# A change to a kernel

A Trainium2 kernel in raw Bass. Each change is traced through the code before it is run; then its result is given, and at the end why.

## The inputs

From the reference program:

~~~python
D_MODEL = 1024
BATCH = 1
SEQ = 512
DEPTH = 2
N_HEADS = D_MODEL // 128
HEAD_DIM = 64
ATTN_W = N_HEADS * 2 * HEAD_DIM
CONV_CH = D_MODEL
CONV_K = 31
D_FF = ((8 * D_MODEL // 3 + 255) // 256) * 256
NUM_BUCKETS = 32
MAX_DISTANCE = 128
Q_BLOCK = 128
N_BRANCH = 2
MIX_IN = 3 * ATTN_W + 2 * CONV_CH + N_BRANCH * D_MODEL
N_MOD = 9
EPS = 1e-6
kernel_name = "hybrid_diffattn_conformer_conv_macaron_adaln"
_drawn_inputs = setup_inputs
def setup_inputs(seed: int = 0) -> dict:
    key = jax.random.key(seed)
    ks = jax.random.split(key, 32)
    def nrm(k, shape, scale):
        return jax.random.normal(k, shape, jnp.float32) * scale
    def gain(k, shape):
        return 1.0 + 0.05 * jax.random.normal(k, shape, jnp.float32)
    L, D = DEPTH, D_MODEL
    return {
        "x": nrm(ks[0], (BATCH, SEQ, D), 1.0),
        "c": nrm(ks[1], (BATCH, D), 1.0),
        "ffn1_norm": gain(ks[2], (L, D)),
        "ffn1_w_in": nrm(ks[3], (L, D, 2 * D_FF), D ** -0.5),
        "ffn1_w_out": nrm(ks[4], (L, D_FF, D), D_FF ** -0.5),
        "mix_norm": gain(ks[5], (L, D)),
        "w_mix_in": nrm(ks[6], (L, D, MIX_IN), D ** -0.5),
        "lambda_q1": nrm(ks[7], (L, HEAD_DIM), 0.1),
        "lambda_k1": nrm(ks[8], (L, HEAD_DIM), 0.1),
        "lambda_q2": nrm(ks[9], (L, HEAD_DIM), 0.1),
        "lambda_k2": nrm(ks[10], (L, HEAD_DIM), 0.1),
        "subln_gain": gain(ks[11], (L, 2 * HEAD_DIM)),
        "w_attn_branch": nrm(ks[12], (L, ATTN_W, D), ATTN_W ** -0.5),
        "conv_dw": nrm(ks[13], (L, CONV_K, CONV_CH), CONV_K ** -0.5),
        "conv_dw_bias": nrm(ks[14], (L, CONV_CH), 0.02),
        "conv_ln_gain": gain(ks[15], (L, CONV_CH)),
        "conv_ln_bias": nrm(ks[16], (L, CONV_CH), 0.02),
        "w_conv_branch": nrm(ks[17], (L, CONV_CH, D), CONV_CH ** -0.5),
        "w_mix_out": nrm(ks[18], (L, D, D), D ** -0.5),
        "ffn2_norm": gain(ks[19], (L, D)),
        "ffn2_w_in": nrm(ks[20], (L, D, 2 * D_FF), D ** -0.5),
        "ffn2_w_out": nrm(ks[21], (L, D_FF, D), D_FF ** -0.5),
        "ada_w": nrm(ks[22], (L, D, N_MOD * D), 0.5 * D ** -0.5),
        "ada_b": nrm(ks[23], (L, N_MOD * D), 0.02),
        "rel_bias": nrm(ks[24], (N_HEADS, NUM_BUCKETS), 0.5),
        "final_norm": gain(ks[25], (D,)),
    }
def setup_inputs(seed=0):
    import zlib
    import numpy as np
    out = dict(_drawn_inputs(seed))
    spreads = {}
    factors = {'ffn1_norm': 5.051,
     'mix_norm': 4.316,
     'lambda_q1': 5.259,
     'lambda_k1': 59.56,
     'lambda_q2': 8.0,
     'lambda_k2': 8.0,
     'subln_gain': 6.356,
     'conv_dw_bias': 8.0,
     'conv_ln_gain': 6.245,
     'conv_ln_bias': 28.801,
     'ffn2_norm': 5.474}
    for name, (base, spread) in spreads.items():
        noise = np.random.default_rng([zlib.crc32(name.encode()), seed]).standard_normal(out[name].shape)
        drawn = base * np.exp(spread * noise) if base else spread * noise
        out[name] = __import__('jax').numpy.asarray(drawn.astype(out[name].dtype))
    for name, factor in factors.items():
        out[name] = (out[name] * factor).astype(out[name].dtype)
    return out
~~~

## The kernel

This version passes the check below. Parts that the changes do not touch are left out, as marked.

~~~python
import math
from contextlib import ExitStack
import numpy as np
import concourse.bass as bass
from concourse import mybir
from concourse.bass import ds
F32 = mybir.dt.float32
F32R = mybir.dt.float32r
ACT = mybir.ActivationFunctionType
ALU = mybir.AluOpType
P = 128
D = 1024
TOK = 512
DEPTH = 2
HEADS = D // 128
# ... lines 16 to 19 left out
BUCKETS = 32
# ... lines 21 to 23 left out
KT = D // P
FT = FF // P
QB = TOK // P
NMOD = 9
# ... lines 28 to 39 left out
    out, at = {}, 0
# ... lines 41 to 52 left out
UNITS = 3 * KT + HEADS + KT
UNIT_NORM = (0, KT, UNITS - KT)
UNIT_HEAD, UNIT_LN = 2 * KT, 2 * KT + HEADS
ZERO_FFN1, ZERO_CONV, ZERO_LN, ZERO_MO, ZERO_FFN2, ZEROS = 1, 2, 3, 4, 5, 5
LN_MEAN, LN_VAR = KT // 2 - 1, 5
LN_UNITS = {5: (0, 1), 6: (2, 3, 4), 7: (5, 6, 7)}
# ... lines 59 to 65 stand in the diff
    dist = (TOK - 1) - x
    n = np.maximum(dist, 0)
    exact = BUCKETS // 2
    nf = np.maximum(n, 1).astype(np.float32)
    large = exact + (np.log(nf / np.float32(exact)) / np.float32(math.log(MAXDIST / exact))
                     * np.float32(BUCKETS - exact)).astype(np.int32)
    large = np.minimum(large, BUCKETS - 1)
    bucket = np.where(n < exact, n, large)
    sel = np.zeros((BUCKETS + 1, x.size), np.float32)
    ok = dist >= 0
    sel[bucket[ok], x[ok]] = 1.0
    sel[BUCKETS, ~ok] = 1.0
    return sel
def build(nc, a, onehot, out):
    ctx = ExitStack()
    names = {}
    def sem(name):
        if name not in names:
            names[name] = ctx.enter_context(nc.semaphore(name))
        return names[name]
    place = [(nc.sbuf_base + 31) // 32 * 32]
    def at(name, shape, dt, offset=None):
        size = int(np.prod(shape[1:])) * 4
        if offset is None:
            offset = place[0]
            place[0] += (size + 31) // 32 * 32
        assert offset + size <= nc.sbuf_usable_end - 64, name
        return nc.alloc_sbuf_tensor_at(name, shape, dt, offset=offset)
    KB = 1024
    X = at("x_res", [P, KT, TOK], F32)
    h0 = place[0]
    HHI = at("h_hi", [P, KT, TOK], F32R)
    HLO = at("h_lo", [P, KT, TOK], F32R)
# ... lines 99 to 104 left out
    SSUM = at("running_sum", [P, TOK], F32)
    RSTD = at("rstd", [P, TOK], F32)
    T = [at(f"scaled{i}", [P, TOK], F32) for i in range(2)]
# ... lines 108 to 111 left out
    ACC = at("ada_acc", [P, D], F32)
# ... lines 113 to 117 left out
    ident = at("ident", [P, P], F32)
    invd = at("inv_d", [P, P], F32)
    PT = at("params", [P, DEPTH * PC], F32)
    PT2 = at("params2", [P, 2 * KT], F32)
    CA = at("c_act", [P, KT], F32)
    MODC = at("modulation", [P, DEPTH * NMOD * KT], F32)
    AC = at("norm_scale", [P, 3, KT], F32)
    GC = at("gates", [P, 3, KT], F32)
    CW = at("conv_taps", [P, DEPTH * HEADS, CK], F32)
# ... lines 127 to 132 stand in the diff
    subg = at("subln", [P, DEPTH], F32)
    mx = at("row_max", [P, 2, 2], F32)
    nmx = at("neg_row_max", [P, 2, 2], F32)
# ... lines 136 to 140 left out
    AOHI = at("ao_hi", [P, KT, TOK], F32R, r0)
    AOLO = at("ao_lo", [P, KT, TOK], F32R, r0 + 16 * KB)
    C = at("conv", [P, KT, TOK], F32, r0 + 32 * KB)
    CHI = at("conv_hi", [P, KT, TOK], F32R, r0 + 32 * KB)
    GA = at("gate_a", [P, KT, TOK], F32, r0 + 48 * KB)
    MHI = at("merged_hi", [P, KT, TOK], F32R, r0 + 48 * KB)
    MLO = HLO
# ... lines 148 to 151 left out
    OT = at("o_t", [P, TOK], F32, mr0)
    V = at("v", [P, QB, P], F32, ph + 6 * KB)
    WT = at("weights_t", [P, QB, TOK], F32, ph + 8 * KB)
    GB = at("gate_b", [P, KT, TOK], F32, ph)
# ... lines 156 to 159 left out
    Z = at("glu", [P, TOK + 32], F32, z0)
    CAB = [at(f"conv_part{i}", [P, TOK], F32, z0 + 2176 + 2 * KB * i) for i in range(2)]
    CP = at("conv_pool", [P, TOK], F32, z0 + 2176 + 4 * KB)
# ... lines 163 to 165 left out
    PV = [at(f"param_rows{l}", [P, P], F32, s0 + 512 * l) for l in range(DEPTH)]
    PV2 = at("param_rows2", [P, P], F32, s0 + 1024)
    OH = at("onehot_sb", [P, TOK + P], F32, s0 + 1536)
    TBR = at("table_rows", [P, BUCKETS], F32, s0 + 4096)
    TB = at("table_t", [P, HEADS], F32, s0 + 4224)
    TBX = at("table_wide", [P, HEADS, P], F32, s0 + 4256)
    LV = at("lambda_rows", [P, DEPTH, 4, HD], F32, s0 + 8352)
    ACC0 = at("ada_acc_first", [P, 2 * D], F32, h0 + 16 * KB)
    BR = [at(f"bias_row{i}", [P, TOK + P], F32, h0 + 8 * KB + 2560 * i) for i in range(2)]
    CWR = at("tap_rows", [P, DEPTH, D], F32, h0)
    YO = at("y_rows", [P, QB, D], F32, r0)
    bank = [ctx.enter_context(nc.psum_tensor(f"bank{i}", [P, TOK], F32)) for i in range(8)]
    G = bank[0:2]
    S = bank[2:4]
# ... lines 180 to 185 stand in the diff
        return view[:, ds(j * width, width)]
    X2, C2, GA2, GB2 = flat(X), flat(C), flat(GA), flat(GB)
    SHI2, SLO2, MHI2, MLO2 = flat(SHI), flat(SLO), flat(MHI), flat(MLO)
    AOHI2, AOLO2, CW2 = flat(AOHI), flat(AOLO), flat(CW)
    BD = nc.dram_tensor("bias_rows", [HEADS + 1, P * (TOK + P)], F32, kind="Internal")
# ... lines 191 to 204 left out
    def _(sp):
        def slab(pair, slot, src, n=8):
            sp.wait_ge(w_lo[slot], pair)
            sp.dma_start(raw[slot][:, 0:n, :], src).then_inc(w_raw[slot], 16)
# ... lines 209 to 212 left out
        for l in range(DEPTH):
# ... lines 214 to 216 left out
            for name, n in rows:
                sp.dma_start(PV[l][r:r + n, :], a[name][l, :].rearrange("(r c) -> r c", c=P)).then_inc(sem("rows_in"), 16)
# ... lines 219 to 249 left out
    def _(pool):
        for k in range(KT):
            pool.dma_start(ADA0[:, k, :], w_ada[:, k, 0:2 * D]).then_inc(sem(f"ada0_in{k}"), 16)
        pool.memset(ident[:, :], 0.0).then_inc(sem("ident0"), 1)
        pool.memset(invd[:, :], 1.0 / D).then_inc(sem("consts"), 1)
        pool.memset(eps[:, :], EPS).then_inc(sem("consts"), 1)
# ... lines 256 to 261 left out
        def carry_wait():
            pool.tensor_tensor(spare[:, 0:1], eps[:, 0:1], eps[:, 0:1], ALU.add)
# ... lines 264 to 268 left out
        def pool_taps(l, h):
            q = h + l * HEADS
            pool.wait_ge(sem("z_ready"), q + 1)
            pool.wait_ge(sem("c_ready"), q)
            pool.tensor_copy(tapw[:, :], CW2[:, ds(q * CK + DVE_TAPS, POOL_TAPS)]).then_inc(sem("tapw_ready"), 1)
            pool.wait_ge(sem("tapw_ready"), q + 1)
            carry_wait()
            for n in range(POOL_TAPS):
                t = DVE_TAPS + n
                tmp = tap_tmp[n % 2][:, :]
                dst = CP[:, :] if n == 0 else tmp
                pool.tensor_scalar(dst, Z[:, t:t + TOK], tapw[:, n:n + 1], 0.0, ALU.mult, ALU.add)\
                    .then_inc(sem("ptap_mul"), 1)
                if n == 0:
                    continue
                pool.wait_ge(sem("ptap_mul"), q * POOL_TAPS + (n + 1))
                if n > 1:
# ... lines 286 to 291 stand in the diff
        with pool.Fori(0, DEPTH) as l:
            with pool.Fori(0, CHUNKS_IN[0]) as g:
                ada_chunk(l, g + 2, l * NMOD + g)
            with pool.Fori(0, CHUNKS_OUT) as g:
                ada_chunk(l, g + (2 + CHUNKS_IN[0]), l * NMOD + CHUNK_SEQ["ffn1_out"] + g)
# ... lines 297 to 299 left out
            with pool.Fori(0, CHUNKS_IN[1]) as g:
                pool.wait_ge(acc_read[1], l * USES + USE0["mo"])
                ada_chunk(1, g, l * NMOD + CHUNK_SEQ["ffn2_in"] + g)
        for i in range(4):
            pool.wait_ge(sem(f"ada_in{i}"), DEPTH * NMOD * (KT // 4) * 16)
    @block.scalar
    def _(act):
        def w_hi_part(pair, slot, n=8):
            act.wait_ge(w_raw[slot], (pair + 1) * 16)
# ... lines 309 to 314 stand in the diff
        def unit_split(u, b, first, hi, func, scale, bias):
            act.wait_ge(sem("unit_t"), u + 1)
# ... lines 317 to 328 stand in the diff
            act.activation(SQ[:, :], tile(X2, j), ACT.Square).then_inc(sem("sq_ready"), 1)
        act.dma_start(PV2[KT:2 * KT, :], a["c"][0, :].rearrange("(r c) -> r c", c=P)).then_inc(sem("rows2_in"), 16)
        act.dma_start(PV2[0:KT, :], a["final_norm"].rearrange("(r c) -> r c", c=P)).then_inc(sem("rows2_in"), 16)
# ... lines 332 to 334 left out
        act.dma_start(OH[0:BUCKETS + 1, :], onehot).then_inc(sem("table_in"), 16)
        for l in range(DEPTH):
            for n, name in enumerate(("lambda_q1", "lambda_k1", "lambda_q2", "lambda_k2")):
                act.dma_start(LV[:, l, n, :], bass.AP(a[name].tensor, l * HD, [[0, P], [1, HD]]))\
                    .then_inc(sem("lambda_in"), 16)
        act.wait_ge(sem("pt_ready"), 1)
        act.activation(CA[:, :], PT2[:, KT:2 * KT], ACT.Silu).then_inc(sem("ca_ready"), 1)
        act.wait_ge(sem("consts"), 4)
        for j in range(KT):
            act.wait_ge(sem("xp_ready"), j + 1)
            act.activation(X[:, j, :], bank[2 + j % 2][:, :], ACT.Copy).then_inc(sem("x_ready"), 1)
# ... lines 346 to 348 left out
        for l in range(DEPTH):
            act.activation(CW2[:, l * HEADS * CK:(l + 1) * HEADS * CK], G[l][:, 0:HEADS * CK], ACT.Copy)\
# ... lines 351 to 353 left out
        for h in range(HEADS):
            act.wait_ge(sem("br_ready"), h + 1)
            if h >= 2:
# ... lines 357 to 364 stand in the diff
            if h == 0:
                act.dma_start(BD[HEADS, :].rearrange("(p x) -> p x", p=P), BR[0][:, :]).then_inc(sem("br_again"), 16)
        for i in range(2):
# ... lines 368 to 370 left out
        def load_bias_tile(h):
            src = BD[ds(h, 1), :]
            src = bass.AP(src.tensor, src.offset + (P - 1), [[TOK + P - 1, P], [1, TOK]])
            act.dma_start(BT[:, :], src).then_inc(sem("bt_in"), 16)
        load_bias_tile(0)
        with act.Fori(0, DEPTH) as l:
            for w in range(2):
                n_in, n_out = f"ffn{w + 1}_in", f"ffn{w + 1}_out"
                norm_units(l, 2 * w)
                with act.Fori(0, FT) as i:
# ... lines 381 to 384 left out
                    act.activation(T[0][:, :], G[0][:, :], ACT.Tanh, scale=0.5).then_inc(sem("g_tanh"), 1)
                    w_hi_part(p + 1, 1)
                    act.wait_ge(acc_read[1], u + 1)
                    act.activation(tile(SHI2, i), F[0][:, :], ACT.Copy).then_inc(sem("s_hi"), 1)
# ... lines 389 to 397 left out
                def weights(i, hh):
                    act.wait_ge(sem("t_ready"), hh * 4 + (QB - i))
                    act.activation(WT[:, 0:i + 1, i * P:(i + 1) * P],
                                   TP[i % 2][:, 0:(i + 1) * P].rearrange("p (j t) -> p j t", t=P),
                                   ACT.Copy).then_inc(sem("wt_ready"), 1)
                def head_output(hh):
                    act.wait_ge(sem("o_ready"), hh + 1)
                    act.activation(OT[:, :], O[:, :], ACT.Copy).then_inc(sem("o_copied"), 1)
                    act.activation(SQ[:, :], O[:, :], ACT.Square).then_inc(sem("o_read"), 1)
                def mix(h, first):
                    hh = l * HEADS + h
                    p = l * PAIRS + PAIR0["mix"] + h * 3
                    b = l * USES + USE0["mix"] + h * 3
                    def exps(i):
                        par, si, n = i % 2, hh * 4 + (QB - 1 - i), (i + 1) * P
                        act.wait_ge(sem("nmax_ready"), si + 1)
                        for m in range(2):
                            act.activation(PR[par][m][:, 0:n], PR[par][m][:, 0:n], ACT.Exp, bias=nmx[:, par, m:m + 1],
                                           accum_out=rsum[:, par, m:m + 1]).then_inc(sem("exp_done"), 1)
                    if not first:
                        weights(1, hh - 1)
                    w_hi_part(p + 1, 0)
                    act.activation(QT[:, :], G[0][:, :], ACT.Copy, scale=HD ** -0.5).then_inc(acc_read[0], 1)
                    if not first:
                        weights(0, hh - 1)
                        head_output(hh - 1)
                    w_hi_part(p + 1, 1)
                    act.activation(KTT[:, :], G[1][:, :], ACT.Copy).then_inc(acc_read[1], 1)
                    if not first:
                        root(l * AUXN + AUX_HEAD + h - 1, l * UNITS + UNIT_HEAD + h - 1, float(D // P))
# ... lines 428 to 435 stand in the diff
                    act.activation(T[1][:, :], G[1][:, :], ACT.Copy, scale=0.5).then_inc(acc_read[1], 1)
                    act.wait_ge(sem("vtp_ready"), hh + 1)
                    act.activation(V[:, :, :].rearrange("p j e -> p (j e)"), TP[0][:, :], ACT.Copy).then_inc(sem("v_ready"), 1)
                    exps(2)
                    weights(3, hh)
# ... lines 441 to 445 left out
                    weights(2, hh)
# ... lines 447 to 451 left out
                for j in range(KT):
# ... lines 453 to 458 left out
                    if j == 0:
                        weights(0, l * HEADS + HEADS - 1)
                        head_output(l * HEADS + HEADS - 1)
                        root(l * AUXN + AUX_HEAD + HEADS - 1, l * UNITS + UNIT_HEAD + HEADS - 1, float(D // P))
                    w_hi_part(p + 1, 1)
# ... lines 464 to 471 stand in the diff
                    if j in (LN_MEAN, LN_MEAN + 1):
                        for n in range(4 * (j - LN_MEAN), 4 * (j - LN_MEAN) + 4):
                            act.wait_ge(sem("xc_ready"), l * KT + n + 1)
                            act.wait_ge(sem("lnadd"), l * KT + n)
                            act.activation(SQ[:, :], C[:, n, :], ACT.Square).then_inc(sem("lnsq"), 1)
                    if j == LN_VAR:
                        root(l * AUXN + AUX_VAR, l * UNITS + UNIT_LN)
                    for n in LN_UNITS.get(j, ()):
                        unit_split(l * UNITS + UNIT_LN + n, n % 2, n == 0, CHI[:, n, :], ACT.Silu,
                                   PT[:, ds(l * PC + PC_LNG + n, 1)], PT[:, ds(l * PC + PC_LNB + n, 1)])
                with act.Fori(0, KT // 2) as i:
                    for t in range(2):
                        w_hi_part(l * PAIRS + PAIR0["brb"] + i + 1, t)
                        act.wait_ge(sem("merged"), l * KT + i * 2 + (t + 1))
                        act.activation(tile(MHI2, i * 2 + t), F[t][:, :], ACT.Copy).then_inc(sem("m_hi"), 1)
# ... lines 487 to 491 left out
        for j in range(KT):
            act.wait_ge(sem("unit_t"), DEPTH * UNITS + j + 1)
            if j >= 2:
                act.wait_ge(sem("yt_ready"), j - 1)
            act.activation(F[j % 2][:, :], T[j % 2][:, :], ACT.Identity, scale=PT2[:, j:j + 1]).then_inc(sem("fin"), 1)
        act.wait_ge(sem("bt_in"), 16 * (DEPTH * HEADS + 1))
    @block.vector
    def _(dve):
        def w_lo_part(pair, slot, n=8):
            dve.wait_ge(w_hi[slot], pair + 1)
            dve.tensor_tensor(wlo[slot][:, 0:n, :], raw[slot][:, 0:n, :], whi[slot][:, 0:n, :].bitcast(F32),
                              ALU.subtract).then_inc(w_lo[slot], 1)
        def clear_sum():
            dve.memset(SSUM[:, :], 0.0).then_inc(sem("ssum_clear"), 1)
        def sum_cleared(count):
            dve.wait_ge(sem("ssum_clear"), count)
        def reciprocal(aux, r):
            dve.wait_ge(sem("aux_read"), aux + 1)
            dve.reciprocal(RSTD[:, :], RSTD[:, :]).then_inc(sem("rstd_ready"), 1)
            dve.wait_ge(sem("rstd_ready"), r + 1)
# ... lines 512 to 517 stand in the diff
        def norm_units(l, k):
            reciprocal(l * AUXN + AUX_NORM[k], l * RSN + RS_NORM[k])
# ... lines 520 to 528 stand in the diff
                                     op0=ALU.mult, op1=ALU.add).then_inc(acc_read[t], 1)
        def add_square(n8, j):
            dve.wait_ge(sem("sq_ready"), n8 + j + 1)
            dve.wait_ge(sem("ssum_add"), n8 + j)
            dve.tensor_tensor(SSUM[:, :], SSUM[:, :], SQ[:, :], ALU.add).then_inc(sem("ssum_add"), 1)
        def ada_step(seq, k):
            n = seq * KT + k
            dve.wait_ge(sem(f"ada_in{k % 4}"), (seq * (KT // 4) + (k // 4 + 1)) * 16)
            if k == 0:
                dve.wait_ge(sem("mod_summed"), seq + 1)
                ins = dve.tensor_scalar(ACC[:, :], ada_raw[0][:, :], CA[:, 0:1], None, ALU.mult)
            else:
                dve.wait_ge(sem("ada_step"), n)
                ins = dve.scalar_tensor_tensor(out=ACC[:, :], in0=ada_raw[k % 4][:, :], scalar=CA[:, k:k + 1],
                                               in1=ACC[:, :], op0=ALU.mult, op1=ALU.add)
            ins.then_inc(sem("ada_step"), 1)
        def mod_rows(turn):
            dve.wait_ge(sem("mod_summed"), turn + 1)
            dve.wait_ge(sem("mod_turned"), turn)
            dve.tensor_copy(MR[0:64, :], O[0:64, :]).then_inc(sem("mod_copied"), 1)
        def mod_columns(layer, hc, rows, turn):
            dve.wait_ge(sem("mod_turned"), turn + 1)
            dve.tensor_tensor(MODC[:, ds(layer * (NMOD * KT) + hc * 4, rows * 4)], O[:, 0:rows * 4],
                              PT[:, ds(layer * PC + PC_ADA + hc * 4, rows * 4)], ALU.add).then_inc(sem("modc_ready"), 1)
        def scale_columns(l, k):
            return dve.scalar_tensor_tensor(out=AC[:, k, :], in0=MODC[:, ds(l * (NMOD * KT) + (3 * k + 1) * KT, KT)],
                                            scalar=1.0, in1=PT[:, ds(l * PC + PC_NORM[k], KT)], op0=ALU.add, op1=ALU.mult)
        def gate_columns(l, k):
            return dve.tensor_scalar(GC[:, k, :], MODC[:, ds(l * (NMOD * KT) + (3 * k + 2) * KT, KT)],
                                     0.5 if k == 1 else 0.25, None, ALU.mult)
# ... lines 559 to 568 stand in the diff
        dve.tensor_copy(TBX[0:BUCKETS + 1, :, :], TB[0:BUCKETS + 1, :].unsqueeze(2).to_broadcast([BUCKETS + 1, HEADS, P]))\
            .then_inc(sem("tbx_ready"), 1)
        acc = ACC0[:, :]
        dve.wait_ge(sem("ca_ready"), 1)
        for k in range(KT):
            add_square(0, k)
            dve.wait_ge(sem(f"ada0_in{k}"), 16)
            if k == 0:
                dve.tensor_scalar(acc, ADA0[:, 0, :], CA[:, 0:1], None, ALU.mult).then_inc(sem("ada0_step"), 1)
                continue
            dve.wait_ge(sem("ada0_step"), k)
            dve.scalar_tensor_tensor(out=acc, in0=ADA0[:, k, :], scalar=CA[:, k:k + 1], in1=acc,
                                     op0=ALU.mult, op1=ALU.add).then_inc(sem("ada0_step"), 1)
        dve.wait_ge(sem("lambda_in"), 16 * 4 * DEPTH)
        for l in range(DEPTH):
# ... lines 584 to 589 stand in the diff
            w_lo_part(0, s)
        dve.wait_ge(sem("lam_exps"), 1)
        for l in range(DEPTH):
            lam_init = 0.8 - 0.6 * math.exp(-0.3 * l)
            dve.scalar_tensor_tensor(out=nlam[:, l:l + 1], in0=lam_exp[:, 2 * l + 1:2 * l + 2], scalar=lam_init,
                                     in1=lam_exp[:, 2 * l:2 * l + 1], op0=ALU.subtract, op1=ALU.subtract)\
                .then_inc(sem("lam_ready"), 1)
            dve.tensor_scalar(subg[:, l:l + 1], PT[:, l * PC + PC_SUB:l * PC + PC_SUB + 1], 1.0 - lam_init, None,
                              ALU.mult).then_inc(sem("lam_ready"), 1)
        dve.wait_ge(sem("lam_ready"), 2 * DEPTH)
        with dve.Fori(0, DEPTH) as l:
            for w in range(2):
                n_in, n_out = f"ffn{w + 1}_in", f"ffn{w + 1}_out"
                if w == 0:
                    dve.wait_ge(sem("modc_ready"), l * NMOD + 1)
                    scale_columns(l, 0).then_inc(sem("ac_ready"), 1)
                norm_units(l, 2 * w)
                def ffn_tile(i, seq=0, steps=()):
# ... lines 608 to 612 left out
                    dve.scalar_tensor_tensor(out=T[1][:, :], in0=T[0][:, :], scalar=1.0, in1=G[0][:, :],
                                             op0=ALU.add, op1=ALU.mult).then_inc(acc_read[0], 1)
# ... lines 615 to 620 left out
                    dve.tensor_tensor(F[0][:, :], G[1][:, :], T[1][:, :], ALU.mult).then_inc(acc_read[1], 1)
# ... lines 622 to 638 left out
                if w == 0:
                    dve.wait_ge(sem("modc_ready"), l * NMOD + CHUNKS_IN[0] + 1)
# ... lines 641 to 666 left out
                dve.wait_ge(sem("modc_ready"), l * NMOD + CHUNKS_IN[0] + CHUNKS_OUT + 1)
# ... lines 668 to 675 left out
                def taps(h, lo, hi):
                    q = l * HEADS + h
                    for t in range(lo, hi):
# ... lines 679 to 684 stand in the diff
                            ins = dve.tensor_scalar(CAB[1][:, :], Z[:, 1:1 + TOK], wt, None, ALU.mult)
                        else:
                            dve.wait_ge(sem("tap_done"), q * DVE_TAPS + (t - 1))
# ... lines 688 to 705 stand in the diff
                    b = l * USES + USE0["mix"] + h * 3
                    uh = l * UNITS + UNIT_HEAD + h - 1
                    def conv(lo, hi):
                        if not first:
                            taps(h - 1, lo, hi)
                    def scores(i):
                        par, r, n = i % 2, QB - 1 - i, (i + 1) * P
                        si = hh * 4 + r
                        dve.wait_ge(sem("s_ready"), si + 1)
                        dve.wait_ge(sem("t_ready"), si - 1 if r >= 2 else hh * 4)
                        dve.memset(spare[:, 1:2], 0.0)
                        for m in range(2):
                            dve.tensor_tensor_reduce(PR[par][m][:, 0:n], S[m][:, 0:n], BT[:, TOK - n:TOK], 1.0, NEG,
                                                     ALU.add, ALU.max, mx[:, par, m:m + 1]).then_inc(sem("max_done"), 1)
                        dve.wait_ge(sem("max_done"), (si + 1) * 2)
                        dve.tensor_scalar(nmx[:, par, :], mx[:, par, :], -1.0, None, ALU.mult).then_inc(sem("nmax_ready"), 1)
                    def combine(i):
# ... lines 723 to 728 left out
                        dve.tensor_scalar(rlam[:, par:par + 1], rinv[:, par, 1:2], nlam[:, ds(l, 1)], None, ALU.mult)\
                            .then_inc(sem("comb"), 1)
                        dve.wait_ge(sem("comb"), si * 3 + 2)
                        dve.tensor_scalar(p1, p1, rlam[:, par:par + 1], None, ALU.mult).then_inc(sem("comb"), 1)
                        dve.wait_ge(sem("comb"), si * 3 + 3)
                        dve.scalar_tensor_tensor(out=p0, in0=p0, scalar=rinv[:, par, 0:1], in1=p1,
                                                 op0=ALU.mult, op1=ALU.add).then_inc(sem("w_ready"), 1)
                    conv(0, 5)
                    w_lo_part(p + 1, 0)
                    conv(5, 13)
                    w_lo_part(p + 1, 1)
# ... lines 740 to 751 stand in the diff
                    conv(16, 18)
# ... lines 753 to 769 stand in the diff
                with dve.Fori(1, HEADS) as h:
                    mix(h, False)
                dve.wait_ge(acc_read[1], l * USES + USE0["gb"])
                for j in range(KT):
                    p = l * PAIRS + PAIR0["gb"] + j
                    for t in range(2):
                        w_lo_part(p + 1, t)
                        if j >= KT // 2:
                            n = 2 * (j - KT // 2) + t
                            dve.scalar_tensor_tensor(out=GA[:, n, :], in0=GA[:, n, :], scalar=1.0, in1=G[t][:, :],
                                                     op0=ALU.add, op1=ALU.mult).then_inc(acc_read[t], 1)
                        if j == 0 and t == 0:
                            taps(HEADS - 1, 0, 4)
# ... lines 783 to 796 stand in the diff
                        sum_cleared(l * ZEROS + 1 + ZERO_LN)
                    if j in (LN_MEAN, LN_MEAN + 1):
                        n0 = 4 * (j - LN_MEAN)
                        for n in range(n0, n0 + 5):
                            if n < n0 + 4:
                                dve.tensor_tensor(C[:, n, :], C[:, n, :], F[1][:, :], ALU.subtract).then_inc(sem("xc_ready"), 1)
                            if n > n0:
                                dve.wait_ge(sem("lnsq"), l * KT + n)
                                dve.wait_ge(sem("lnadd"), l * KT + n - 1)
                                dve.tensor_tensor(SSUM[:, :], SSUM[:, :], SQ[:, :], ALU.add).then_inc(sem("lnadd"), 1)
# ... lines 807 to 809 left out
                    for n in (*units, None):
                        ul = l * UNITS + UNIT_LN
# ... lines 812 to 816 left out
                with dve.Fori(0, KT // 2) as i:
                    for t in range(2):
# ... lines 819 to 822 left out
                        dve.scalar_tensor_tensor(out=T[t][:, :], in0=tile(GB2, j), scalar=1.0, in1=G[t][:, :],
                                                 op0=ALU.add, op1=ALU.mult).then_inc(acc_read[t], 1)
                        dve.wait_ge(acc_read[t], l * USES + USE0["brb"] + i + 1)
                        dve.wait_ge(sem("m_lo"), l * KT + j)
                        dve.tensor_tensor(F[t][:, :], tile(GA2, j), T[t][:, :], ALU.add).then_inc(sem("merged"), 1)
# ... lines 828 to 839 left out
        for j in range(KT + 2):
            if j < KT:
                if j == 0:
                    dve.wait_ge(sem("unit_hi"), DEPTH * UNITS)
                if j >= 2:
                    dve.wait_ge(sem("fin"), j - 1)
                dve.tensor_tensor(T[j % 2][:, :], X[:, j, :], RSTD[:, :], ALU.mult).then_inc(sem("unit_t"), 1)
# ... lines 847 to 852 left out
    def _(pe):
        def slab(pair, slot, acc, hi, lo, k0=0, n=8, first=True, last=True, ready=None, at=()):
# ... lines 855 to 883 left out
        def mean(aux, src):
            pe.wait_ge(sem("aux_read"), aux)
            pe.matmul(AUX[:, :], invd[:, :], src, start=True, stop=True).then_inc(sem("aux_ready"), 1)
# ... lines 887 to 895 left out
        def mod_turn(turn, rows):
            pe.wait_ge(sem("mod_copied"), turn + 1)
            for q in range(4):
                mm = pe.matmul(O[:, q:4 * rows:4], MR[0:64, q * P:(q + 1) * P], ident[0:64, 0:rows], start=True, stop=True)
# ... lines 900 to 902 left out
        pe.transpose(O[:, 0:2 * KT], PV2[0:2 * KT, :], ident[0:2 * KT, 0:2 * KT]).then_inc(sem("ptp_ready"), 1)
        for j in range(KT):
            if j >= 2:
                pe.wait_ge(sem("sq_ready"), j - 1)
            for t in range(QB):
                if j == 0:
                    pe.wait_ge(sem(f"x_in{t}"), 16)
# ... lines 910 to 920 stand in the diff
            for h in range(HEADS):
                mm = pe.transpose(G[l][:, h * CK:(h + 1) * CK], CWR[0:CK, l, h * P:(h + 1) * P], ident[0:CK, 0:CK])
# ... lines 923 to 933 stand in the diff
        mod_turn(0, 4)
        with pe.Fori(0, DEPTH) as l:
            pe.wait_ge(sem("o_read"), l * HEADS)
            for w in range(2):
                n_in, n_out = f"ffn{w + 1}_in", f"ffn{w + 1}_out"
                norm_mean(l * AUXN + AUX_NORM[2 * w], (l * 3 + 2 * w + 1) * KT)
                def ffn_tile(i):
# ... lines 941 to 943 left out
                    slab(p, 0, G[0][:, :], HHI, HLO)
                    pe.wait_ge(acc_read[1], u)
                    slab(p, 1, G[1][:, :], HHI, HLO)
                for b in range(2):
                    pe.wait_ge(acc_read[b], l * USES + USE0[n_in])
                two_slabs(l * PAIRS + PAIR0[n_in], HHI, HLO,
                          lambda k: pe.wait_ge(sem("unit_lo"), l * UNITS + UNIT_NORM[2 * w] + k + 1))
# ... lines 951 to 981 left out
                def turn_weights(i, hh):
                    si = hh * 4 + (QB - 1 - i)
                    pe.wait_ge(sem("w_ready"), si + 1)
                    if i == 2:
                        pe.wait_ge(sem("v_ready"), hh + 1)
# ... lines 987 to 991 left out
                def values(hh):
                    pe.wait_ge(sem("wt_ready"), hh * 4 + 4)
                    pe.wait_ge(sem("o_read"), hh)
# ... lines 995 to 1000 left out
                def mix(h, first):
                    hh = l * HEADS + h
# ... lines 1003 to 1011 left out
                    def turn_v():
                        pe.wait_ge(acc_read[0], b + 2)
                        pe.wait_ge(sem("wt_ready"), hh * 4)
# ... lines 1015 to 1017 left out
                    if first:
                        for t in range(2):
                            pe.wait_ge(acc_read[t], b)
                        two_slabs(p, HHI, HLO,
                                  lambda k: pe.wait_ge(sem("unit_lo"), l * UNITS + UNIT_NORM[1] + k + 1))
# ... lines 1023 to 1050 left out
                pe.wait_ge(sem("csum"), (l + 1) * KT)
                mean(l * AUXN + AUX_MEAN, SSUM[:, :])
                with pe.Fori(0, LN_VAR + 1 - KT // 2) as i:
                    pe.wait_ge(sem("unit_lo"), l * UNITS + UNIT_HEAD + HEADS)
# ... lines 1055 to 1059 left out
                with pe.Fori(0, KT // 2) as i:
                    for t in range(2):
                        pe.wait_ge(acc_read[t], l * USES + USE0["brb"] + i)
                        slab(l * PAIRS + PAIR0["brb"] + i, t, G[t][:, :], CHI, CLO,
                             ready=lambda k: pe.wait_ge(sem("unit_lo"), l * UNITS + UNIT_LN + k + 1))
# ... lines 1065 to 1098 left out
~~~

## The check

Each version is built for the chip and then run in the instruction-level simulator with its race detector on. The run must end, and the outputs must be finite and agree with the reference within bounds. A version can fail by a data race, a semaphore race, a deadlock, NaN or inf, wrong values, a read of memory that it has not written, or a refusal by the build. The simulator fills memory that was never written with NaN and refuses most reads of bytes that still belong to an earlier tile. The race detector takes semaphore waits and drains, with what follows from them, as order. Queue order serves between TensorE's matmuls and transposes, except in the row-tile case below; on another engine it does not order a compute instruction's write after an earlier compute instruction's read, whatever the distance. It also counts as data races, when nothing orders them, two engines on one PSUM bank and 32-partition quadrant, reads included; two matmuls from different row tiles of one tiling mode into one bank and quadrant; and two Pool instructions in which different Q7 cores both read or both write the same 16 partitions, the cores being counted from each operand's start partition. A wait on an engine's compute instruction covers its earlier compute instructions. Most reads of SBUF or PSUM bytes last written under another tensor's name are refused, padding included.

## Change 1, to the kernel above

~~~diff
--- before.py
+++ after.py
@@ -59,7 +59,7 @@
 PC_NORM = (0, 8, 16)
 PC_DWB, PC_LNG, PC_LNB, PC_SUB, PC_ADA = 24, 32, 40, 48, 49
 PC = PC_ADA + NMOD * KT
-DVE_TAPS = 23
+DVE_TAPS = 21
 POOL_TAPS = CK - DVE_TAPS
 def bias_selection():
     x = np.arange(TOK + P)
@@ -127,6 +127,7 @@
     tapw = at("pool_taps", [P, POOL_TAPS], F32)
     spare = at("spare", [P, 2], F32)
     eps = at("eps", [P, 1], F32)
+    root_warm = at("root_warm", [P, 1], F32)
     lam_dot = at("lam_dot", [P, 2 * DEPTH], F32)
     lam_exp = at("lam_exp", [P, 2 * DEPTH], F32)
     nlam = at("neg_lambda", [P, DEPTH], F32)
@@ -180,6 +181,7 @@
     TP = bank[4:6]
     O = bank[6]
     AUX = bank[7]
+    ROW_BANKS = ((O, AUX), (TP[1], TP[0]))
     def flat(t):
         return t[:, :, :].rearrange("p k t -> p (k t)")
     def tile(view, j, width=TOK):
@@ -286,6 +288,18 @@
                     pool.wait_ge(sem("ptap_add"), q * (POOL_TAPS - 2) + (n - 1))
                 pool.tensor_tensor(CP[:, :], CP[:, :], tmp, ALU.add)\
                     .then_inc(sem("cp_ready" if n == POOL_TAPS - 1 else "ptap_add"), 1)
+            c = tile(C2, h)
+            pool.wait_ge(sem("tap_done"), (q + 1) * DVE_TAPS)
+            pool.wait_ge(sem("cp_ready"), q + 1)
+            pool.tensor_tensor(CP[:, :], CP[:, :], CAB[0][:, :], ALU.add).then_inc(sem("c_part"), 1)
+            pool.wait_ge(sem("c_part"), q + 1)
+            carry_wait()
+            pool.tensor_tensor(c, CP[:, :], CAB[1][:, :], ALU.add).then_inc(sem("c_ready"), 1)
+            pool.wait_ge(sem("csum"), q)
+            pool.wait_ge(sem("ssum_clear"), l * ZEROS + 1 + ZERO_CONV)
+            pool.wait_ge(sem("c_ready"), q + 1)
+            carry_wait()
+            pool.tensor_tensor(SSUM[:, :], SSUM[:, :], c, ALU.add).then_inc(sem("csum"), 1)
         pool.wait_ge(sem("ada0_step"), KT)
         pool.wait_ge(sem("lam_dots"), 2 * DEPTH)
         pool.wait_ge(sem("br_ready"), HEADS)
@@ -309,6 +323,7 @@
             act.wait_ge(w_used[slot], pair)
             act.activation(whi[slot][:, 0:n, :], raw[slot][:, 0:n, :], ACT.Copy).then_inc(w_hi[slot], 1)
         def root(aux, unit, scale=1.0):
+            act.activation(root_warm[:, :], eps[:, :], ACT.Sqrt)
             act.wait_ge(sem("aux_ready"), aux + 1)
             act.wait_ge(sem("unit_t"), unit)
             act.activation(RSTD[:, :], AUX[:, :], ACT.Sqrt, bias=eps[:, 0:1], scale=scale).then_inc(sem("aux_read"), 1)
@@ -317,12 +332,15 @@
             act.wait_ge(sem("unit_lo"), u if first else u - 1)
             act.activation(F[b][:, :], T[b][:, :], func, bias=bias, scale=scale).then_inc(sem("unit_f"), 1)
             act.activation(hi, T[b][:, :], func, bias=bias, scale=scale).then_inc(sem("unit_hi"), 1)
+        def unit_hi(u, b, hi, bias=0.0):
+            act.wait_ge(sem("unit_t"), u + 1)
+            act.activation(hi, T[b][:, :], ACT.Identity, bias=bias).then_inc(sem("unit_hi"), 1)
         def norm_units(l, k):
             root(l * AUXN + AUX_NORM[k], l * UNITS + UNIT_NORM[k])
             act.wait_ge(sem("ac_ready"), l * 3 + (k + 1))
             for j in range(KT):
-                unit_split(l * UNITS + UNIT_NORM[k] + j, j % 2, j == 0, HHI[:, j, :], ACT.Identity,
-                           AC[:, k, j:j + 1], MODC[:, ds(l * (NMOD * KT) + 3 * k * KT + j, 1)])
+                unit_hi(l * UNITS + UNIT_NORM[k] + j, j % 2, HHI[:, j, :],
+                        MODC[:, ds(l * (NMOD * KT) + 3 * k * KT + j, 1)])
         def square_x(bank_use, t, n8, j):
             act.wait_ge(acc_read[t], bank_use + 1)
             act.wait_ge(sem("ssum_add"), n8 + j)
@@ -357,8 +375,8 @@
                 act.wait_ge(sem(f"br_out{h % 2}"), 16 * (h // 2))
             if h == 2:
                 act.wait_ge(sem("br_again"), 16)
-            act.activation(BR[h % 2][:, 0:TOK], O[:, :], ACT.Copy).then_inc(sem("br_part"), 1)
-            act.activation(BR[h % 2][:, TOK:TOK + P], AUX[:, 0:P], ACT.Copy).then_inc(sem("br_copied"), 1)
+            act.activation(BR[h % 2][:, 0:TOK], ROW_BANKS[h % 2][0][:, :], ACT.Copy).then_inc(sem("br_part"), 1)
+            act.activation(BR[h % 2][:, TOK:TOK + P], ROW_BANKS[h % 2][1][:, 0:P], ACT.Copy).then_inc(sem("br_copied"), 1)
             act.wait_ge(sem("br_copied"), h + 1)
             act.wait_ge(sem("br_part"), h + 1)
             act.dma_start(BD[h, :].rearrange("(p x) -> p x", p=P), BR[h % 2][:, :]).then_inc(sem(f"br_out{h % 2}"), 16)
@@ -428,8 +446,7 @@
                     w_hi_part(p + 2, 0)
                     act.activation(VT[:, :], G[0][:, :], ACT.Copy).then_inc(acc_read[0], 1)
                     if not first:
-                        unit_split(l * UNITS + UNIT_HEAD + h - 1, 0, True, tile(AOHI2, h - 1), ACT.Identity,
-                                   subg[:, ds(l, 1)], 0.0)
+                        unit_hi(l * UNITS + UNIT_HEAD + h - 1, 0, tile(AOHI2, h - 1))
                     exps(3)
                     w_hi_part(p + 2, 1)
                     act.wait_ge(sem("z_ready"), hh)
@@ -464,8 +481,7 @@
                     if j < KT // 2:
                         act.activation(GB[:, 2 * j + 1, :], G[1][:, :], ACT.Tanh, scale=0.5).then_inc(acc_read[1], 1)
                     if j == 0:
-                        unit_split(l * UNITS + UNIT_HEAD + HEADS - 1, 0, True, AOHI[:, HEADS - 1, :], ACT.Identity,
-                                   subg[:, ds(l, 1)], 0.0)
+                        unit_hi(l * UNITS + UNIT_HEAD + HEADS - 1, 0, AOHI[:, HEADS - 1, :])
                     if j == LN_MEAN:
                         act.wait_ge(sem("aux_ready"), l * AUXN + AUX_MEAN + 1)
                         act.activation(F[1][:, :], AUX[:, :], ACT.Copy).then_inc(sem("aux_read"), 1)
@@ -512,6 +528,18 @@
         def unit_scale(u, b, first, src):
             dve.wait_ge(sem("unit_hi"), u if first else u - 1)
             dve.tensor_tensor(T[b][:, :], src, RSTD[:, :], ALU.mult).then_inc(sem("unit_t"), 1)
+        def unit_gain(u, b, first, src, gain):
+            dve.wait_ge(sem("unit_lo"), u if first else u - 1)
+            dve.scalar_tensor_tensor(out=T[b][:, :], in0=src, scalar=gain, in1=RSTD[:, :],
+                                     op0=ALU.mult, op1=ALU.mult).then_inc(sem("unit_t"), 1)
+        def unit_lo(u, b, lo, hi, shift=None):
+            dve.wait_ge(sem("unit_hi"), u + 1)
+            if shift is None:
+                ins = dve.tensor_tensor(lo, T[b][:, :], hi.bitcast(F32), ALU.subtract)
+            else:
+                ins = dve.scalar_tensor_tensor(out=lo, in0=T[b][:, :], scalar=shift, in1=hi.bitcast(F32),
+                                               op0=ALU.add, op1=ALU.subtract)
+            ins.then_inc(sem("unit_lo"), 1)
         def unit_rest(u, b, lo, hi):
             dve.wait_ge(sem("unit_hi"), u + 1)
             dve.tensor_tensor(lo, F[b][:, :], hi.bitcast(F32), ALU.subtract).then_inc(sem("unit_lo"), 1)
@@ -520,9 +548,10 @@
             u = l * UNITS + UNIT_NORM[k]
             for j in range(KT + 1):
                 if j < KT:
-                    unit_scale(u + j, j % 2, j == 0, X[:, j, :])
+                    unit_gain(u + j, j % 2, j == 0, X[:, j, :], AC[:, k, j:j + 1])
                 if j:
-                    unit_rest(u + (j - 1), (j - 1) % 2, HLO[:, j - 1, :], HHI[:, j - 1, :])
+                    unit_lo(u + (j - 1), (j - 1) % 2, HLO[:, j - 1, :], HHI[:, j - 1, :],
+                            MODC[:, ds(l * (NMOD * KT) + (3 * k * KT + j - 1), 1)])
         def update_x(pair, slot, bank_use, t, k, j):
             dve.wait_ge(w_used[slot], pair + 1)
             dve.scalar_tensor_tensor(out=tile(X2, j), in0=G[t][:, :], scalar=GC[:, k, ds(j, 1)], in1=tile(X2, j),
@@ -559,10 +588,8 @@
         dve.memset(TB[BUCKETS:BUCKETS + 1, :], NEG).then_inc(sem("tb_rows"), 1)
         clear_sum()
         sum_cleared(1)
-        for n, (dst, src) in enumerate(((PT2[:, :], O[:, 0:2 * KT]), (PT[:, 0:PC], TP[0][:, 0:PC]),
-                                        (PT[:, PC:2 * PC], TP[1][:, 0:PC]))):
-            dve.wait_ge(sem("ptp_ready"), n + 1)
-            dve.tensor_copy(dst, src).then_inc(sem("pt_ready"), 1)
+        dve.wait_ge(sem("ptp_ready"), 1)
+        dve.tensor_copy(PT2[:, :], O[:, 0:2 * KT]).then_inc(sem("pt_ready"), 1)
         dve.wait_ge(sem("tbp_ready"), 1)
         dve.tensor_copy(TB[0:BUCKETS, :], TP[0][0:BUCKETS, 0:HEADS]).then_inc(sem("tb_rows"), 1)
         dve.wait_ge(sem("tb_rows"), 2)
@@ -584,6 +611,9 @@
             for n in range(2):
                 dve.tensor_tensor_reduce(LV[:, l, 2 * n, :], LV[:, l, 2 * n, :], LV[:, l, 2 * n + 1, :], 1.0, 0.0,
                                          ALU.mult, ALU.add, lam_dot[:, 2 * l + n:2 * l + n + 1]).then_inc(sem("lam_dots"), 1)
+        for l in range(DEPTH):
+            dve.wait_ge(sem("ptp_ready"), l + 2)
+            dve.tensor_copy(PT[:, l * PC:(l + 1) * PC], TP[l][:, 0:PC]).then_inc(sem("pt_ready"), 1)
         mod_rows(0)
         mod_columns(0, 0, 4, 0)
         for s in range(2):
@@ -679,6 +709,7 @@
                         wt = CW2[:, ds(q * CK + t, 1)]
                         if t == 0:
                             dve.wait_ge(sem("z_ready"), q + 1)
+                            dve.wait_ge(sem("c_ready"), q)
                             ins = dve.tensor_scalar(CAB[0][:, :], Z[:, 0:TOK], wt, PT[:, ds(l * PC + PC_DWB + h, 1)],
                                                     ALU.mult, ALU.add)
                         elif t == 1:
@@ -688,18 +719,6 @@
                             ins = dve.scalar_tensor_tensor(out=CAB[t % 2][:, :], in0=Z[:, t:t + TOK], scalar=wt,
                                                            in1=CAB[t % 2][:, :], op0=ALU.mult, op1=ALU.add)
                         ins.then_inc(sem("tap_done"), 1)
-                def join(h):
-                    q = l * HEADS + h
-                    c = tile(C2, h)
-                    dve.wait_ge(sem("tap_done"), q * DVE_TAPS + DVE_TAPS)
-                    dve.tensor_tensor(c, CAB[0][:, :], CAB[1][:, :], ALU.add).then_inc(sem("c_part"), 1)
-                    dve.wait_ge(sem("c_part"), q + 1)
-                    dve.wait_ge(sem("cp_ready"), q + 1)
-                    dve.tensor_tensor(c, c, CP[:, :], ALU.add).then_inc(sem("c_ready"), 1)
-                    dve.wait_ge(sem("c_ready"), q + 1)
-                    dve.wait_ge(sem("csum"), q)
-                    sum_cleared(l * ZEROS + 1 + ZERO_CONV)
-                    dve.tensor_tensor(SSUM[:, :], SSUM[:, :], c, ALU.add).then_inc(sem("csum"), 1)
                 def mix(h, first):
                     hh = l * HEADS + h
                     p = l * PAIRS + PAIR0["mix"] + h * 3
@@ -740,12 +759,12 @@
                     conv(13, 16)
                     if not first:
                         reciprocal(l * AUXN + AUX_HEAD + h - 1, l * RSN + RS_HEAD + h - 1)
-                        unit_scale(uh, 0, True, OT[:, :])
+                        unit_gain(uh, 0, True, OT[:, :], subg[:, ds(l, 1)])
                     w_lo_part(p + 2, 0)
                     dve.wait_ge(sem("bt_in"), (hh + 1) * 16)
                     scores(3)
                     if not first:
-                        unit_rest(uh, 0, tile(AOLO2, h - 1), tile(AOHI2, h - 1))
+                        unit_lo(uh, 0, tile(AOLO2, h - 1), tile(AOHI2, h - 1))
                     scores(2)
                     w_lo_part(p + 2, 1)
                     combine(3)
@@ -753,17 +772,17 @@
                     combine(2)
                     scores(1)
                     w_lo_part(p + 3, 0)
-                    conv(18, 20)
+                    conv(18, 19)
                     scores(0)
                     combine(1)
-                    conv(20, 22)
+                    conv(19, 20)
                     w_lo_part(p + 3, 1)
                     combine(0)
-                    conv(22, 23)
-                    if not first:
-                        join(h - 1)
+                    conv(20, DVE_TAPS)
                     dve.wait_ge(acc_read[0], b + 3)
                     dve.wait_ge(acc_read[1], b + 2)
+                    dve.wait_ge(sem("cp_ready"), hh)
+                    dve.wait_ge(sem("tap_done"), hh * DVE_TAPS)
                     dve.scalar_tensor_tensor(out=Z[:, PADL:PADL + TOK], in0=F[1][:, :], scalar=1.0, in1=T[1][:, :],
                                              op0=ALU.add, op1=ALU.mult).then_inc(sem("z_ready"), 1)
                 mix(0, True)
@@ -783,14 +802,13 @@
                     if j == 0:
                         uh = l * UNITS + UNIT_HEAD + HEADS - 1
                         reciprocal(l * AUXN + AUX_HEAD + HEADS - 1, l * RSN + RS_HEAD + HEADS - 1)
-                        unit_scale(uh, 0, True, OT[:, :])
+                        unit_gain(uh, 0, True, OT[:, :], subg[:, ds(l, 1)])
                         taps(HEADS - 1, 4, 6)
-                        unit_rest(uh, 0, AOLO[:, HEADS - 1, :], AOHI[:, HEADS - 1, :])
+                        unit_lo(uh, 0, AOLO[:, HEADS - 1, :], AOHI[:, HEADS - 1, :])
                     if j == 1:
                         taps(HEADS - 1, 6, 16)
                     if j == 2:
                         taps(HEADS - 1, 16, DVE_TAPS)
-                        join(HEADS - 1)
                     if j == LN_MEAN:
                         dve.wait_ge(sem("aux_read"), l * AUXN + AUX_MEAN + 1)
                         clear_sum()
@@ -910,11 +928,7 @@
                 mm = pe.transpose(bank[2 + j % 2][:, t * P:(t + 1) * P], XS[:, t, j * P:(j + 1) * P], ident[:, :])
             mm.then_inc(sem("xp_ready"), 1)
             if j == 1:
-                pe.wait_ge(sem("rows_in"), 16 * 8 * DEPTH)
-                pe.transpose(TP[0][:, 0:PC], PV[0][0:PC, :], ident[0:PC, 0:PC]).then_inc(sem("ptp_ready"), 1)
-                pe.transpose(TP[1][:, 0:PC], PV[1][0:PC, :], ident[0:PC, 0:PC]).then_inc(sem("ptp_ready"), 1)
                 pe.wait_ge(sem("table_in"), 32)
-                pe.wait_ge(sem("pt_ready"), 3)
                 pe.transpose(TP[0][0:BUCKETS, 0:HEADS], TBR[0:HEADS, :], ident[0:HEADS, 0:HEADS]).then_inc(sem("tbp_ready"), 1)
         pe.wait_ge(sem("taps_in"), 16 * DEPTH)
         for l in range(DEPTH):
@@ -923,11 +937,16 @@
             mm.then_inc(sem("tapsp_ready"), 1)
         pe.wait_ge(sem("tbx_ready"), 1)
         for h in range(HEADS):
-            pe.wait_ge(sem("br_copied"), h)
-            pe.matmul(O[:, :], TBX[0:BUCKETS + 1, h, :], OH[0:BUCKETS + 1, 0:TOK], start=True, stop=True)
-            pe.matmul(AUX[:, 0:P], TBX[0:BUCKETS + 1, h, :], OH[0:BUCKETS + 1, TOK:TOK + P], start=True, stop=True)\
+            if h >= 2:
+                pe.wait_ge(sem("br_copied"), h - 1)
+            wide, narrow = ROW_BANKS[h % 2]
+            pe.matmul(wide[:, :], TBX[0:BUCKETS + 1, h, :], OH[0:BUCKETS + 1, 0:TOK], start=True, stop=True)
+            pe.matmul(narrow[:, 0:P], TBX[0:BUCKETS + 1, h, :], OH[0:BUCKETS + 1, TOK:TOK + P], start=True, stop=True)\
                 .then_inc(sem("br_ready"), 1)
         pe.wait_ge(sem("br_copied"), HEADS)
+        pe.wait_ge(sem("rows_in"), 16 * 8 * DEPTH)
+        for l in range(DEPTH):
+            pe.transpose(TP[l][:, 0:PC], PV[l][0:PC, :], ident[0:PC, 0:PC]).then_inc(sem("ptp_ready"), 1)
         pe.wait_ge(sem("cw_ready"), DEPTH)
         pe.wait_ge(sem("ada0_step"), KT)
         mod_sum(0, ACC0, 4)
~~~

### Trace

1. The hunks, in order.
- Constants: `DVE_TAPS` 23 to 21, so `POOL_TAPS` 8 to 10. New `root_warm` [P,1]. `ROW_BANKS = ((O, AUX), (TP[1], TP[0]))`.
- Pool: the conv join and the `SSUM` add move from DVE's `join` to `pool_taps`.
- Scalar: a dummy Sqrt in `root`. `unit_hi` replaces `unit_split` in norms and heads. Bias-row copies read `ROW_BANKS`.
- Vector: `unit_gain` and `unit_lo` replace `unit_scale` and `unit_rest` in norms and heads. The PT copies move after the lambda dots. `taps` gains `c_ready`, and the Z write gains `cp_ready` and `tap_done`.
- Tensor: the PV transposes move from the x loop to after the bias rows. The bias rows alternate banks.

2. Taps. Vector now runs t = 0..20, split 0-5-13-16-18-19-20-21, and 0-4-6-16-21 for the last head: 21 either way. Pool runs 10. `ptap_add` gets n = 1..8, which is `POOL_TAPS - 2` = 8. `tapw` grows by 8 bytes per partition and `root_warm` takes 32, so the space change is small.

3. Pool join, q = 0: `tap_done >= 21`, `cp_ready >= 1`, CP += CAB0, `c_part >= 1`, c = CP + CAB1, `csum >= 0`, the clear, `c_ready >= 1`, SSUM += c. At q = 1, `c_ready >= 1` precedes the new CP write and covers the old CP read. Could Vector overwrite CAB while Pool reads it? At t = 0 it waits `c_ready >= q`, which is the previous head's final read. All these Pool operands start at partition 0 and lie in SBUF, so each core keeps its own 16 partitions.

4. Does the join deadlock? In mix h, `conv` works on head h-1 and needs the join of h-2. That join needs `tap_done` (h-1)*21, which mix h-1 reached. The Z write of hh needs `cp_ready >= hh`, meaning Pool taps of hh-1, fed by `z_ready` hh. No cycle. Those two Z waits also cover all Pool and Vector reads of the old Z. Tensor's `csum` (l+1)*KT still precedes the mean, and the clear follows `aux_read` of that mean.

5. Units. `unit_gain(u+j)` with j = 2 waits `unit_lo >= u+1`, so unit u, the last user of T[0], has been read by both engines. With j = 7 it waits `unit_lo >= u+6`, so unit u+5, the last user of T[1], is done. Is AC visible to Vector as a scalar? `scale_columns` precedes `reciprocal`, whose `rstd_ready` wait covers it. Could Scalar's ffn Tanh overwrite T[0] before `unit_lo` read it? Tensor's first slab waits `unit_lo` for all eight k before finishing G[0], and Tanh reads G[0]. The shift column `3*k*KT + j - 1` matches the bias column in `unit_hi`, and the algebra is unchanged: src*gain*RSTD + shift.

6. Later users of T. After the last head's `unit_lo`, Vector's taps 6 to 15 wait on their own `tap_done`, which covers that read before the LN units write T. RSTD is guarded by `unit_t` in `root`, since `unit_gain` raises `unit_t` on completion. `root_warm` reads eps after `consts >= 4`, and nobody reads its result.

7. Bias rows. h = 0 uses O and AUX, h = 1 uses TP[1] and TP[0], h = 2 waits `br_copied >= 1`, h = 7 waits 6. Is TP[0] free at h = 1? The TB copy out of TP[0] precedes `tbx_ready` on Vector, and Tensor waits for that. O's PT2 copy is covered by the same wait. Scalar reads one pair while Tensor writes the other, so no bank is shared at once.

8. PT later. The transposes follow `br_copied >= 8`, so TP is free. Vector's copies wait `ptp_ready` 2 and 3. `mod_columns(0, ...)` reads PT after `mod_turned >= 1`; that follows `mod_copied`, raised by a Vector instruction after the copies. CA needs only `pt_ready >= 1`, which still comes first. No deadlock: the bias rows need TBX, not PT.

9. PV's lifetime is what the move stretches. PV[0] and PV[1] sit at s0 to s0+1024, beside OH (s0+1536), TBX (s0+4256 to 8352) and LV (s0+8352 to 10400). Who takes this staging space next? Pool, just before the ada DMA loops, executes `wait_ge(sem("ada0_step"), KT)`, `wait_ge(sem("lam_dots"), 2 * DEPTH)`, `wait_ge(sem("br_ready"), HEADS)`. `lam_dots` marks the last read of LV, and `br_ready` the last reads of TBX and OH. Those are releases of this region to the `ada_chunk` DMAs, which fill `ada_raw[0..3]`, 4 KiB each. The line placing `ada_raw` is left out, as is the body of `ada_chunk`; the three waits are the printed evidence that it overlies s0.

10. Before the change, both PV transposes preceded the bias matmuls on Tensor's queue, so `br_ready >= 8` covered them: matmuls complete in program order. Now the order is the eighth `br_ready`, then `wait_ge(sem("br_copied"), HEADS)`, then `rows_in`, then `pe.transpose(TP[l][:, 0:PC], PV[l][0:PC, :], ...)`. `br_ready` reaches 8 before those transposes issue. The Pool waits are unchanged: `lam_dots` is raised before Vector waits `ptp_ready` 2, and `ada0_step` KT earlier still. None implies that PV has been read.

11. The first chunk, seq 0, writes an `ada_raw` slot as its first use, so no earlier `ada_step` needs to hold it. Its DMA is free as soon as the three waits pass, while Tensor still waits for Scalar's last bias copies. Per the Trainium skill's DMA page, ordering comes from a completion semaphore, and none joins the PV reads to this DMA. If `ada_raw` starts at s0, slot 0 overwrites PV[0] and PV[1] unordered with the transposes.

12. Weighing. The joins, units and bank alternation close on their semaphores. What remains is the PV read moved past the releases Pool waits on. That gives a data race, with overwritten parameter rows as its possible consequence; the detector should report the race first. The doubt is the unprinted placement of `ada_raw`. The forecast is a data race.

Verdict before the run: it fails with a data race (chance of passing: 25 in 100).

### Result

The version passed the check.

## Why change 1 passed

A near version failed with a data race:

~~~text
RaceCondition: Single-core race (core 0)
WRITE(glu_117) without proper synchronization with prior op READ(glu_117) which is DVE instruction #419, but this WRITE is only synchronized with DVE instructions through #417.
[cut]
~~~

From that version to this one:

~~~diff
--- before.py
+++ after.py
@@ -291,11 +291,13 @@
             c = tile(C2, h)
             pool.wait_ge(sem("tap_done"), (q + 1) * DVE_TAPS)
-            pool.tensor_tensor(c, CAB[0][:, :], CAB[1][:, :], ALU.add).then_inc(sem("c_part"), 1)
+            pool.wait_ge(sem("cp_ready"), q + 1)
+            pool.tensor_tensor(CP[:, :], CP[:, :], CAB[0][:, :], ALU.add).then_inc(sem("c_part"), 1)
             pool.wait_ge(sem("c_part"), q + 1)
-            pool.wait_ge(sem("cp_ready"), q + 1)
-            pool.tensor_tensor(c, c, CP[:, :], ALU.add).then_inc(sem("c_ready"), 1)
-            pool.wait_ge(sem("c_ready"), q + 1)
+            carry_wait()
+            pool.tensor_tensor(c, CP[:, :], CAB[1][:, :], ALU.add).then_inc(sem("c_ready"), 1)
             pool.wait_ge(sem("csum"), q)
             pool.wait_ge(sem("ssum_clear"), l * ZEROS + 1 + ZERO_CONV)
+            pool.wait_ge(sem("c_ready"), q + 1)
+            carry_wait()
             pool.tensor_tensor(SSUM[:, :], SSUM[:, :], c, ALU.add).then_inc(sem("csum"), 1)
         pool.wait_ge(sem("ada0_step"), KT)
@@ -708,5 +710,5 @@
                         if t == 0:
                             dve.wait_ge(sem("z_ready"), q + 1)
-                            dve.wait_ge(sem("c_part"), q)
+                            dve.wait_ge(sem("c_ready"), q)
                             ins = dve.tensor_scalar(CAB[0][:, :], Z[:, 0:TOK], wt, PT[:, ds(l * PC + PC_DWB + h, 1)],
                                                     ALU.mult, ALU.add)
@@ -781,4 +783,5 @@
                     dve.wait_ge(acc_read[1], b + 2)
                     dve.wait_ge(sem("cp_ready"), hh)
+                    dve.wait_ge(sem("tap_done"), hh * DVE_TAPS)
                     dve.scalar_tensor_tensor(out=Z[:, PADL:PADL + TOK], in0=F[1][:, :], scalar=1.0, in1=T[1][:, :],
                                              op0=ALU.add, op1=ALU.mult).then_inc(sem("z_ready"), 1)
~~~

The easiest place to break is the overwrite of `Z` at the end of `mix`. Head hh-1's taps read `Z` on Vector, and the gated product then overwrites it on Vector. The check states that queue order there does not order a write after an earlier read.

Each tap from tap 2 on waits `q * DVE_TAPS + (t - 1)`, so tap 20 guarantees only taps 0 to 18. The `comb` waits in `combine(0)` come after tap 19 and cover it. In the near version no printed Vector wait between `conv(20, DVE_TAPS)` and the `Z` write covers tap 20; `cp_ready` covers only Pool's reads.

The message names a write of glu ordered through Vector #417 but not after read #419. Likely #419 is tap 20, and #417 the `p1` multiply that the last `comb` wait covers.

`dve.wait_ge(sem("tap_done"), hh * DVE_TAPS)` closes it: at hh = 1 it needs 21, which tap 20 supplies. Before the change, the Vector `join` waited for every tap, and that wait left with it.

The reordered Pool join also holds: its last read of `CAB[1]` raises `c_ready`, which tap 0 awaits. Whether the near version's unordered write harms a chip is not run.

The trace in hindsight. Step 9 went wrong, and steps 11 and 12 built the forecast on it; step 10 is right that none of the three printed waits covers the moved `PV` reads. Step 9 called the waits on `lam_dots` and `br_ready` "releases of this region to the `ada_chunk` DMAs" and inferred that `ada_raw` covers `PV`. No printed line places `ada_raw`. The waits name readers of `LV`, `TBX` and `OH`; none names `ptp_ready`, the signal of a `PV` read, so they fit a buffer that misses `PV` just as well. The pass shows that the supposed race was not reported; whether the placement or an unprinted wait accounts for that is not shown. The printed code supported an open question, not a verdict.

Step 4 reached the deciding place: "Those two Z waits also cover all Pool and Vector reads of the old Z." That is right, but it did not say that tap 20 is otherwise uncovered.

Step 2 understated the space: `tapw` grows from 32 to 40 bytes, but rounding to 32 makes its slot grow by 32.

To carry over. When a block moves off an engine, list the waits it carried and check the next overwrite of the buffer against the last reads on that same engine. Do not infer a buffer's address from the waits in front of its DMA.
